# A change to a kernel

A Trainium2 kernel in Tile. Each change is traced through the code before it is run; then its result is given, and at the end why.

## The inputs

From the reference program:

~~~python
D_MODEL = 1024
BATCH = 1
SEQ = 4096
DEPTH = 1
HEAD_DIM = 64
SB_HEADS = 8
SW_HEADS = 8
SW_KV_HEADS = 2
SB_WIDTH = SB_HEADS * HEAD_DIM
SW_WIDTH = SW_HEADS * HEAD_DIM
SW_KV_WIDTH = SW_KV_HEADS * HEAD_DIM
MIX_WIDTH = SB_WIDTH + SW_WIDTH
WINDOW = 128
BLOCK = 128
RMS_EPS = 1e-6
NEG_INF = -1e30
IN_SPLIT_SIZES = (SB_WIDTH, SB_WIDTH, SB_WIDTH, SB_WIDTH, SW_WIDTH, SW_KV_WIDTH, SW_KV_WIDTH, SW_WIDTH)
IN_WIDTH = 4 * SB_WIDTH + 2 * SW_WIDTH + 2 * SW_KV_WIDTH
kernel_name = "hymba_stickbreak_swa_sink_adaln"
_drawn_inputs = setup_inputs
def setup_inputs(seed: int = 0) -> dict:
    key = jax.random.key(seed)
    ks = jax.random.split(key, 11)
    D = D_MODEL
    x = jax.random.normal(ks[0], (BATCH, SEQ, D), jnp.float32)
    c = jax.random.normal(ks[1], (BATCH, D), jnp.float32)
    w_ada = jax.random.normal(ks[2], (DEPTH, D, 3 * D), jnp.float32) * (0.5 * D ** -0.5)
    b_ada = jax.random.normal(ks[3], (DEPTH, 3 * D), jnp.float32) * 0.01
    norm_g = 1.0 + 0.01 * jax.random.normal(ks[4], (DEPTH, D), jnp.float32)
    w_in = jax.random.normal(ks[5], (DEPTH, D, IN_WIDTH), jnp.float32) * (D ** -0.5)
    sinks = jax.random.normal(ks[6], (DEPTH, SW_HEADS), jnp.float32) * 0.5
    w_out = jax.random.normal(ks[7], (DEPTH, MIX_WIDTH, D), jnp.float32) * (MIX_WIDTH ** -0.5)
    final_g = 1.0 + 0.01 * jax.random.normal(ks[8], (D,), jnp.float32)
    return {"x": x, "c": c, "w_ada": w_ada, "b_ada": b_ada, "norm_g": norm_g,
            "w_in": w_in, "sinks": sinks, "w_out": w_out, "final_g": final_g}
def setup_inputs(seed=0):
    import zlib
    import numpy as np
    out = dict(_drawn_inputs(seed))
    spreads = {}
    factors = {'b_ada': 8.0, 'norm_g': 8.0, 'sinks': 200.0, 'final_g': 200.0}
    for name, (base, spread) in spreads.items():
        noise = np.random.default_rng([zlib.crc32(name.encode()), seed]).standard_normal(out[name].shape)
        drawn = base * np.exp(spread * noise) if base else spread * noise
        out[name] = __import__('jax').numpy.asarray(drawn.astype(out[name].dtype))
    for name, factor in factors.items():
        out[name] = (out[name] * factor).astype(out[name].dtype)
    return out
~~~

## The kernel

This version passes the check below.

~~~python
from contextlib import ExitStack
import concourse.bass as bass
import concourse.tile as tile
from concourse import mybir
from concourse._compat import with_exitstack
F32 = mybir.dt.float32
F16 = mybir.dt.float16
BF16 = mybir.dt.bfloat16
I32 = mybir.dt.int32
AF = mybir.ActivationFunctionType
ALU = mybir.AluOpType
PSUM = bass.MemoryType.PSUM
DRAM = bass.MemoryType.DRAM
D = 1024
KD = D // 128
NCH = 26
VCH = (8, 9, 10, 11, 21)
SBQ, SBK, SBV, SBG, SWQ, SWK, SWV, SWG = 0, 4, 8, 12, 16, 20, 21, 22
T = 512
NB = T // 128
EPS = 1e-6
HS = 16.0
WS = 1024.0
PROJ = 1.0 / (HS * WS)
YS = 1.0 / 16.0
OUTS = 1.0 / (YS * WS)
NEG = -1e30
OORD = (4, 5, 6, 7, 0, 1, 2, 3)
TICK = 5200.0
LAG, LAG2, TAIL = 7000.0, 2000.0, 3500.0
PASSES = ((0, 0), (0, 1), (1, 0))
class Ring:
    def __init__(self, pool, n):
        self.pool, self.n, self.at = pool, n, {}
    def tile(self, shape, dtype, tag=None, name=None):
        if tag is None:
            return self.pool.tile(shape, dtype, name=name)
        i = self.at.get(tag, 0)
        self.at[tag] = i + 1
        return self.pool.tile(shape, dtype, tag=f"{tag}{i % self.n}", name=name)
class Kern:
    def __init__(self, tc, x, c, w_ada, b_ada, norm_g, w_in, sinks, w_out, final_g, out):
        self.tc, self.nc = tc, tc.nc
        self.x, self.c, self.w_ada, self.b_ada, self.norm_g = x[0], c, w_ada[0], b_ada, norm_g
        self.w_in, self.sinks, self.w_out, self.final_g, self.out = w_in[0], sinks, w_out[0], final_g, out[0]
        self.S = self.x.shape[0]
        self.NS = self.S // T
        self.general = False
    def open_const(self, ctx):
        tc, nc = self.tc, self.nc
        p = ctx.enter_context(tc.tile_pool(name="const", bufs=1))
        self.const = p
        d = ctx.enter_context(tc.tile_pool(name="dram", bufs=1, space=DRAM))
        self.wsc = {i: d.tile([128, KD, 2, 128], F16, name=f"wsc{i}") for i in range(NCH) if i not in VCH}
        self.ident = p.tile([128, 128], F32, name="ident")
        self.wo = p.tile([128, KD, 2, D], F16, name="wo")
        self.wv = p.tile([128, KD, 2, 640], F16, name="wv")
        self.bias = p.tile([128, 256], BF16, name="bias")
        self.d1 = p.tile([128, 4, 256], BF16, name="d1")
        self.ones = p.tile([128, 1], F32, name="ones")
        self.fg = p.tile([128, D], F32, name="fg")
        self.a16 = p.tile([128, KD], F32, name="a16")
        self.s16 = p.tile([128, KD], F32, name="s16")
        self.sink = p.tile([128, 8], F32, name="sink")
        self.nsink = p.tile([128, 8], F32, name="nsink")
        self.mh = p.tile([128, 1], F32, name="mh")
        self.alive = p.tile([128, 4], F32, name="alive")
    def open_work(self, ctx, sfx, bufs):
        self.P = {}
        for nm, n in bufs.items():
            kw = dict(space=PSUM) if nm in ("mm", "z", "pv") else {}
            self.P[nm] = Ring(ctx.enter_context(self.tc.tile_pool(name=nm + sfx, bufs=1, **kw)), n)
    def f32t(self):
        return self.P["f"].tile([128, D], F32, tag="f", name="f")
    def mm(self):
        return self.P["mm"].tile([128, 512], F32, tag="mm", name="mm")
    def setup_small(self):
        nc = self.nc
        P = self.P
        rows = P["f"].tile([40, 128], F32, tag="f", name="rows")
        nc.sync.dma_start(out=rows[0:8, :], in_=self.c.rearrange("o (k p) -> (o k) p", p=128))
        nc.sync.dma_start(out=rows[8:16, :], in_=self.norm_g.rearrange("o (k p) -> (o k) p", p=128))
        nc.sync.dma_start(out=rows[16:40, :], in_=self.b_ada.rearrange("o (k p) -> (o k) p", p=128))
        nc.gpsimd.memset(self.ident, 0.0)
        nc.gpsimd.affine_select(out=self.ident, in_=self.ident, pattern=[[-1, 128]],
                                compare_op=ALU.not_equal, fill=1.0, base=0, channel_multiplier=1)
        nc.vector.memset(self.mh, -0.5)
        nc.vector.memset(self.ones, 1.0)
        nc.vector.memset(self.alive, 0.0)
        ps = self.mm()
        nc.tensor.transpose(ps[:, 0:40], rows[:, :], self.ident[0:40, 0:40])
        col = self.const.tile([128, 40], F32, name="col")
        nc.vector.tensor_copy(col, ps[:, 0:40])
        cond = self.const.tile([128, KD], F32, name="cond")
        nc.scalar.activation(cond, col[:, 0:8], AF.Sigmoid)
        nc.vector.tensor_tensor(out=cond, in0=cond, in1=col[:, 0:8], op=ALU.mult)
        self.col, self.cond = col, cond
    def mod_part(self, which, k, st):
        nc = self.nc
        acc = self.fg
        ck = self.cond[:, k:k + 1]
        if k == 0:
            nc.vector.tensor_scalar(out=acc, in0=st, scalar1=ck, scalar2=None, op0=ALU.mult)
        else:
            nc.vector.scalar_tensor_tensor(out=acc, in0=st, scalar=ck, in1=acc, op0=ALU.mult, op1=ALU.add)
    def mod_load(self, which, k, st):
        self.nc.sync.dma_start(out=st, in_=self.w_ada[k * 128:(k + 1) * 128, which * D:(which + 1) * D])
    def mod_cols(self, which):
        nc = self.nc
        ps = self.P["pv"].tile([128, 512], F32, tag="pv", name="modps")
        for j in range(KD):
            nc.tensor.matmul(out=ps[:, j:j + 1], lhsT=self.fg[:, j * 128:(j + 1) * 128], rhs=self.ones[:, 0:1],
                             start=True, stop=True)
        mod = self.const.tile([128, KD], F32, name=f"mod{which}")
        o = 16 + which * KD
        nc.vector.tensor_tensor(out=mod, in0=ps[:, 0:KD], in1=self.col[:, o:o + KD], op=ALU.add)
        return mod
    def setup_x0(self):
        nc = self.nc
        stage = self.wo.rearrange("p m e n -> p m (e n)").bitcast(F32)
        xs = [self.x_load(self.x[b * 128:(b + 1) * 128, :]) for b in range(2)]
        for k in range(KD):
            self.mod_load(1, k, stage[:, k])
        xs += [self.x_load(self.x[b * 128:(b + 1) * 128, :]) for b in range(2, NB)]
        xT = self.P["hT"].tile([128, KD, T], F32, tag="hT", name="xT")
        for t in xs[:2]:
            self.x_norm(t)
        self.run_later(9)
        for k in range(KD):
            self.mod_part(1, k, stage[:, k])
            self.mod_load(0, k, stage[:, k])
        for t in xs[2:]:
            self.x_norm(t)
        self.run_later(9)
        scale = self.mod_cols(1)
        nc.vector.tensor_scalar(out=self.a16, in0=scale, scalar1=1.0, scalar2=HS, op0=ALU.add, op1=ALU.mult)
        nc.vector.tensor_tensor(out=self.a16, in0=self.a16, in1=self.col[:, 8:16], op=ALU.mult)
        for k in range(KD):
            ps = self.mm()
            for b in range(NB):
                nc.tensor.transpose(ps[:, b * 128:(b + 1) * 128], xs[b][:, k * 128:(k + 1) * 128], self.ident)
            nc.scalar.activation(xT[:, k, :], ps, AF.Identity, scale=self.a16[:, k:k + 1])
        self.stage_load()
        self.stage_load()
        self.stage_load()
        for k in range(KD):
            self.mod_part(0, k, stage[:, k])
        shift = self.mod_cols(0)
        self.stage_split()
        nc.vector.tensor_scalar(out=self.s16, in0=shift, scalar1=HS, scalar2=None, op0=ALU.mult)
        self.spare = xT
        hT = self.hT[0] = self.P["hT"].tile([128, KD, 2, T], F16, tag="hT", name="hT")
        for k in range(KD):
            nc.scalar.activation(hT[:, k, 0, :], xT[:, k, :], AF.Identity, bias=self.s16[:, k:k + 1])
            nc.vector.scalar_tensor_tensor(out=hT[:, k, 1, :], in0=xT[:, k, :], scalar=self.s16[:, k:k + 1],
                                           in1=hT[:, k, 0, :], op0=ALU.add, op1=ALU.subtract)
    def setup_masks(self):
        nc = self.nc
        nc.sync.dma_start(out=self.sink, in_=self.sinks.to_broadcast([128, 8]))
        nc.vector.tensor_scalar(out=self.nsink, in0=self.sink, scalar1=-1.0, scalar2=None, op0=ALU.mult)
        rel = self.P["y32"].tile([128, 256], F32, tag="y32", name="rel")
        nc.gpsimd.iota(rel, pattern=[[-1, 256]], base=128, channel_multiplier=1,
                       allow_small_or_imprecise_dtypes=True)
        nc.vector.tensor_scalar(out=self.bias, in0=rel, scalar1=-1.0, scalar2=None, op0=ALU.mult)
        nc.gpsimd.affine_select(out=self.bias, in_=self.bias, pattern=[[-1, 256]], compare_op=ALU.is_ge,
                                fill=NEG, base=128, channel_multiplier=1)
        nc.gpsimd.affine_select(out=self.bias, in_=self.bias, pattern=[[1, 256]], compare_op=ALU.is_ge,
                                fill=NEG, base=-1, channel_multiplier=-1)
        nc.gpsimd.memset(self.d1, 1.0)
        nc.gpsimd.affine_select(out=self.d1, in_=self.d1, pattern=[[0, 4], [1, 256]], compare_op=ALU.is_ge,
                                fill=0.0, base=-128, channel_multiplier=-1)
    def setup_wo_items(self):
        nc = self.nc
        st = {}
        def load(i):
            if i >= 2 * KD:
                return
            t = st[i] = self.spare.rearrange("p (a b) t -> p a (b t)", b=2)[:, i % 4, :]
            if i < KD:
                self.mod_load(2, i, t)
            else:
                nc.sync.dma_start(out=t, in_=self.w_out[(i - KD) * 128:(i - KD + 1) * 128, :])
        def gates(i):
            self.mod_part(2, i, st.pop(i))
        def bcast():
            gb = st["gb"] = self.fg
            for k in range(KD):
                sl = gb[:, k * 128:(k + 1) * 128]
                nc.vector.scalar_tensor_tensor(out=sl, in0=self.ident, scalar=self.col[:, 32 + k:33 + k], in1=sl,
                                               op0=ALU.mult, op1=ALU.add)
            ones = self.f32t()[:, 0:128]
            nc.vector.memset(ones, 1.0)
            self.later(5, lambda: spread(ones))
        def spread(ones):
            gb = st["gb"]
            pss = [self.mm(), self.mm()]
            for n in range(2):
                nc.tensor.matmul(out=pss[n], lhsT=ones, rhs=gb[:, n * 512:(n + 1) * 512], start=True, stop=True)
            for n in range(2):
                nc.vector.tensor_scalar(out=gb[:, n * 512:(n + 1) * 512], in0=pss[n], scalar1=WS, scalar2=None,
                                        op0=ALU.mult)
        def wo(i):
            t = st.pop(i)
            m = i - KD
            nc.gpsimd.tensor_tensor(out=t, in0=t, in1=st["gb"], op=ALU.mult)
            nc.scalar.activation(self.wo[:, m, 0, :], t, AF.Copy)
            nc.gpsimd.tensor_tensor(out=self.wo[:, m, 1, :], in0=t, in1=self.wo[:, m, 0, :], op=ALU.subtract)
        def first():
            for i in range(3):
                load(i)
        def step(i):
            load(i + 3)
            gates(i) if i < KD else wo(i)
        out = [(0.0, first)] + [(0.0, lambda i=i: step(i)) for i in range(KD)] + [(0.0, bcast)]
        out += [(0.0, lambda: None)] * 3 + [(0.0, lambda i=i: step(i)) for i in range(KD, 2 * KD)]
        return out + [(0.0, self.load_fg)]
    def stage_load(self):
        if self.spos[0] < len(self.sorder):
            c = self.sorder[self.spos[0]]
            self.spos[0] += 1
            st = self.f32t().rearrange("p (k n) -> p k n", n=128)
            self.nc.sync.dma_start(out=st, in_=self.w_in[:, c * 128:(c + 1) * 128].rearrange("(k p) n -> p k n", p=128))
            self.staged.append(st)
    def stage_split(self):
        nc = self.nc
        if self.spos[1] >= self.spos[0]:
            return
        c = self.sorder[self.spos[1]]
        self.spos[1] += 1
        st = self.staged.pop(0)
        if SBV <= c < SBV + 4:
            dst = self.wv[:, :, :, (c - SBV) * 128:(c - SBV + 1) * 128]
        elif c == SWV:
            dst = self.wv[:, :, :, 512:640]
        else:
            dst = self.wq[(0, c)] = self.P["w"].tile([128, KD, 2, 128], F16, tag="w", name="w")
        nc.scalar.activation(dst[:, :, 0, :], st, AF.Copy, scale=WS)
        nc.vector.scalar_tensor_tensor(out=dst[:, :, 1, :], in0=st, scalar=WS, in1=dst[:, :, 0, :],
                                       op0=ALU.mult, op1=ALU.subtract)
        if c not in VCH:
            nc.sync.dma_start(out=self.wsc[c][:], in_=dst)
    def w_prefetch(self, s, c):
        t = self.wq[(s, c)] = self.P["w"].tile([128, KD, 2, 128], F16, tag="w", name="w")
        self.nc.scalar.dma_start(out=t, in_=self.wsc[c][:])
    def load_fg(self):
        self.nc.sync.dma_start(out=self.fg, in_=self.final_g.unsqueeze(0).to_broadcast([128, D]))
    def rinv(self, ssq):
        nc = self.nc
        r = self.P["sm"].tile([128, 1], F32, tag="r", name="r")
        nc.gpsimd.tensor_scalar(out=r, in0=ssq, scalar1=1.0 / D, scalar2=EPS, op0=ALU.mult, op1=ALU.add)
        nc.gpsimd.tensor_tensor(out=r, in0=r, in1=self.mh, op=ALU.pow)
        return r
    def x_load(self, src):
        xt = self.f32t()
        self.nc.sync.dma_start(out=xt, in_=src)
        return xt
    def ssq(self, xt):
        junk = self.P["h32"].tile([128, D], BF16, tag="h32", name="junk")
        ssq = self.P["sm"].tile([128, 1], F32, tag="ssq", name="ssq")
        self.nc.scalar.activation(junk, xt, AF.Square, accum_out=ssq)
        return self.rinv(ssq)
    def x_norm(self, xt):
        r = self.ssq(xt)
        self.later(2, lambda: self.nc.vector.tensor_scalar(out=xt, in0=xt, scalar1=r, scalar2=None, op0=ALU.mult))
    def later(self, n, fn):
        if self.general:
            fn()
        else:
            self.deferred.append([n, fn])
    def run_later(self, n=1):
        todo = self.deferred
        self.deferred = []
        for d in todo:
            d[0] -= n
            if d[0] <= 0:
                d[1]()
            else:
                self.deferred.append(d)
    def x_items(self, s, row0):
        nc = self.nc
        st = {}
        def load(g):
            for b in (2 * g, 2 * g + 1):
                st[b] = self.x_load(self.x[bass.ds(row0 + b * 128, 128), :])
        def norm(g):
            for b in (2 * g, 2 * g + 1):
                self.x_norm(st[b])
        def tr(g, k):
            if g == 0 and k == 0:
                self.hT[s] = self.P["hT"].tile([128, KD, 2, T], F16, tag="hT", name="hT")
            hT = self.hT[s]
            ps = self.mm()
            for j in range(2):
                for i in range(2):
                    kk = k + j
                    nc.tensor.transpose(ps[:, j * 256 + i * 128: j * 256 + (i + 1) * 128],
                                        st[2 * g + i][:, kk * 128:(kk + 1) * 128], self.ident)
            h = self.P["h32"].tile([128, 2, 256], F32, tag="h32", name="h32")
            for j in range(2):
                kk = k + j
                nc.scalar.activation(h[:, j, :], ps[:, j * 256:(j + 1) * 256], AF.Identity,
                                     bias=self.s16[:, kk:kk + 1], scale=self.a16[:, kk:kk + 1])
            cols = slice(g * 256, (g + 1) * 256)
            nc.vector.tensor_copy(hT[:, k:k + 2, 0, cols], h)
            nc.gpsimd.tensor_tensor(out=hT[:, k:k + 2, 1, cols], in0=h, in1=hT[:, k:k + 2, 0, cols], op=ALU.subtract)
        out = []
        for g in range(2):
            out.append(([(0.0, lambda g=g: load(g))], [(0.0, lambda g=g: norm(g))],
                        [(440.0, lambda g=g, k=k: tr(g, k)) for k in range(0, KD, 2)]))
        return out
    def chunk_items(self, s, c, evac):
        nc = self.nc
        st = {}
        items = []
        def part(k0):
            if k0 == 0:
                st["ps"] = self.mm()
                self.advance_w(s)
            elif k0 == 4 and s == 0 and self.spos[1] < 11:
                self.advance_w(s)
            w, hT, ps = self.wq[(s, c)], self.hT[s], st["ps"]
            for k in range(k0, k0 + 2):
                for i, (a, b) in enumerate(PASSES):
                    nc.tensor.matmul(out=ps, lhsT=w[:, k, a, :], rhs=hT[:, k, b, :],
                                     start=(k == 0 and i == 0), stop=(k == KD - 1 and i == 2))
            if k0 == KD - 2:
                evac(ps)
                del self.wq[(s, c)]
        for k0 in range(0, KD, 2):
            items.append((1300.0, lambda k0=k0: part(k0)))
        return items
    def split_heads(self, ps, dst, scale=(PROJ, PROJ)):
        nc = self.nc
        a, b = scale
        nc.scalar.activation(dst[0:64, 0], ps[0:64], AF.Copy, scale=a)
        nc.scalar.activation(dst[64:128, 1], ps[64:128], AF.Copy, scale=b)
        nc.vector.scalar_tensor_tensor(out=dst[64:128, 0], in0=ps[0:64], scalar=a, in1=dst[0:64, 0],
                                       op0=ALU.mult, op1=ALU.subtract)
        nc.vector.scalar_tensor_tensor(out=dst[0:64, 1], in0=ps[64:128], scalar=b, in1=dst[64:128, 1],
                                       op0=ALU.mult, op1=ALU.subtract)
    def evac_q(self, s, pair):
        def f(ps):
            nc = self.nc
            t = self.P["q"].tile([128, 2, 2, T], F16, tag="q", name="q")
            h = 2 * (pair - 4)
            self.split_heads(ps, t[:, 0], (PROJ, PROJ) if pair < 4 else (PROJ * 2.0 ** (h - 2), PROJ * 2.0 ** (h - 1)))
            nc.sync.dma_start(out=t[0:64, 1], in_=t[64:128, 0])
            nc.sync.dma_start(out=t[64:128, 1], in_=t[0:64, 0])
            self.q[(s, pair)] = t
        return f
    def evac_k(self, s, pair, pool):
        def f(ps):
            t = self.P[pool].tile([128, 2, T], F16, tag=pool, name=pool)
            self.split_heads(ps, t)
            self.k[(s, pair)] = t
        return f
    def evac_g(self, s, pair):
        def f(ps):
            nc = self.nc
            t = self.P["gs"].tile([128, T], F32, tag="gs", name="gs")
            nc.scalar.activation(t, ps, AF.Sigmoid, scale=PROJ)
            nc.vector.scalar_tensor_tensor(out=t, in0=ps, scalar=PROJ * YS / WS, in1=t, op0=ALU.mult, op1=ALU.mult)
            self.g[(s, pair)] = t
        return f
    def v_items(self, s, blk0):
        nc = self.nc
        st = {}
        def evac(ps, tb, cols):
            if tb not in st:
                st[tb] = self.v[blk0 + tb] = self.P["v"].tile([128, 2, 640], F16, tag="v", name="v")
            else:
                self.vready.add(blk0 + tb)
            t = st[tb]
            nc.scalar.activation(t[:, 0, cols], ps, AF.Copy, scale=PROJ)
            nc.vector.scalar_tensor_tensor(out=t[:, 1, cols], in0=ps, scalar=PROJ, in1=t[:, 0, cols],
                                           op0=ALU.mult, op1=ALU.subtract)
        def part(tb, k0):
            if k0 == 0:
                st["ps"] = self.mm()
            hT, ps = self.hT[s], st["ps"]
            for k in range(k0, k0 + 2):
                for i, (b, a) in enumerate(PASSES):
                    nc.tensor.matmul(out=ps, lhsT=hT[:, k, b, tb * 128:(tb + 1) * 128], rhs=self.wv[:, k, a, 0:512],
                                     start=(k == 0 and i == 0), stop=(k == KD - 1 and i == 2))
            if k0 == KD - 2:
                evac(ps, tb, slice(0, 512))
        def shared(tb):
            hT = self.hT[s]
            if tb == 0:
                st["sw"] = self.mm()
            ps = st["sw"][:, tb * 128:(tb + 1) * 128]
            for k in range(KD):
                for i, (b, a) in enumerate(PASSES):
                    nc.tensor.matmul(out=ps, lhsT=hT[:, k, b, tb * 128:(tb + 1) * 128], rhs=self.wv[:, k, a, 512:640],
                                     start=(k == 0 and i == 0), stop=(k == KD - 1 and i == 2))
            if tb == NB - 1:
                for b in range(NB):
                    evac(st["sw"][:, b * 128:(b + 1) * 128], b, slice(512, 640))
        items = []
        for tb in range(NB):
            items.append([(1300.0, lambda tb=tb, k0=k0: part(tb, k0)) for k0 in range(0, KD, 2)])
        items.append([(1350.0, lambda tb=tb: shared(tb)) for tb in range(NB)])
        return items
    def att_s1(self, s, pair, g, st):
        nc = self.nc
        P = self.P
        sw = pair >= 4
        kkey = (s, 4) if sw else (s, pair)
        kt, q = self.k[kkey], self.q[(s, pair)]
        kp = self.kp[4 if sw else pair]
        z = P["z"].tile([128, 4, 256], F32, tag="z", name="z")
        for h in range(2):
            kh = (pair - 4) // 2 if sw else h
            for i in range(2):
                qb = 2 * g + i
                cols = slice(qb * 128, (qb + 1) * 128)
                o = z[:, h * 2 + i, :]
                if qb == 0:
                    for j in range(2):
                        nc.tensor.matmul(out=o[:, 0:128], lhsT=q[:, j, h, cols], rhs=kp[:, kh, :],
                                         start=(j == 0), stop=(j == 1))
                    for j in range(2):
                        nc.tensor.matmul(out=o[:, 128:256], lhsT=q[:, j, h, cols], rhs=kt[:, kh, 0:128],
                                         start=(j == 0), stop=(j == 1))
                else:
                    for j in range(2):
                        nc.tensor.matmul(out=o, lhsT=q[:, j, h, cols], rhs=kt[:, kh, (qb - 1) * 128:(qb + 1) * 128],
                                         start=(j == 0), stop=(j == 1))
        if g == 0 and (not sw or pair == 7):
            nc.sync.dma_start(out=kp, in_=kt[:, :, T - 128:T])
        if not sw:
            nb = P["nb"].tile([128, 4, 256], F32, tag="nb", name="nb")
            be = P["beta"].tile([128, 4, 256], F32, tag="beta", name="beta")
            nc.scalar.activation(nb, z, AF.Sigmoid, scale=-0.125)
            nc.scalar.activation(be, z, AF.Sigmoid, scale=0.125)
            nc.gpsimd.affine_select(out=be[:, :, 128:256], in_=be[:, :, 128:256], pattern=[[0, 4], [-1, 128]],
                                    compare_op=ALU.is_ge, fill=0.0, base=-1, channel_multiplier=1)
            d1 = self.d1.rearrange("p u n -> p (u n)")[:, ::-1]
            nbf = nb.rearrange("p u n -> p (u n)")[:, ::-1]
            nc.vector.tensor_tensor_scan(out=nbf, data0=nbf, data1=d1, initial=1.0, op0=ALU.mult, op1=ALU.max)
            if self.general:
                nc.vector.tensor_copy(self.carry[:, 2 * g:2 * g + 2, 2 * pair:2 * pair + 2].rearrange("p i h -> p h i"),
                                      nb[:, :, 0].rearrange("p (h i) -> p h i", i=2))
            elif s * NB + 2 * g >= 2:
                nc.vector.tensor_tensor(out=self.alive, in0=self.alive, in1=nb[:, :, 0], op=ALU.max)
            nc.vector.tensor_tensor(out=be[:, :, 0:255], in0=be[:, :, 0:255], in1=nb[:, :, 1:256], op=ALU.mult)
            w = be
        else:
            sp = P["nb"].tile([128, 4, 256], F32, tag="nb", name="sp")
            p = P["beta"].tile([128, 4, 256], F32, tag="beta", name="p")
            nm = P["sm"].tile([128, 4], F32, tag="nm", name="nm")
            sm = P["sm"].tile([128, 4], F32, tag="smm", name="smm")
            es = P["sm"].tile([128, 4], F32, tag="es", name="es")
            h0 = (pair - 4) * 2
            first = (s == 0 and g == 0 and not self.general)
            for u in range(4):
                h = h0 + u // 2
                c0 = 128 if (first and u % 2 == 0) else 0
                bias = self.bias0 if (self.general and g == 0 and u % 2 == 0) else self.bias
                nc.vector.tensor_tensor_reduce(out=sp[:, u, c0:256], in0=z[:, u, c0:256], in1=bias[:, c0:256],
                                               scale=-2.0 ** -(h + 1), scalar=self.nsink[:, h:h + 1], op0=ALU.add, op1=ALU.min,
                                               accum_out=nm[:, u:u + 1])
            for u in range(4):
                c0 = 128 if (first and u % 2 == 0) else 0
                if c0:
                    nc.gpsimd.memset(p[:, u, 0:128], 0.0)
                nc.scalar.activation(p[:, u, c0:256], sp[:, u, c0:256], AF.Exp, scale=-1.0, bias=nm[:, u:u + 1],
                                     accum_out=sm[:, u:u + 1])
            sk = self.sink[:, h0:h0 + 2].unsqueeze(2).to_broadcast([128, 2, 2])
            nc.vector.tensor_tensor(out=es.rearrange("p (a b) -> p a b", b=2), in0=nm.rearrange("p (a b) -> p a b", b=2),
                                    in1=sk, op=ALU.add)
            nc.scalar.activation(es, es, AF.Exp)
            nc.vector.tensor_tensor(out=sm, in0=sm, in1=es, op=ALU.add)
            nc.vector.reciprocal(sm, sm)
            for u in range(4):
                nc.gpsimd.tensor_scalar(out=p[:, u, :], in0=p[:, u, :], scalar1=sm[:, u:u + 1], scalar2=1.0,
                                        op0=ALU.mult, op1=ALU.mult)
            w = p
        st["w32"] = w.rearrange("p u n -> p (u n)")
    def split_w(self, st):
        nc = self.nc
        w = st["w32"]
        t = st["w"] = self.P["w16"].tile([128, 2, D], F16, tag="w16", name="w16")
        nc.scalar.activation(t[:, 0], w, AF.Copy, scale=WS)
        nc.vector.scalar_tensor_tensor(out=t[:, 1], in0=w, scalar=WS, in1=t[:, 0], op0=ALU.mult, op1=ALU.subtract)
    def att_s2(self, st):
        wT = st["wT"] = self.P["wT"].tile([128, 2, KD, 128], F16, tag="wT", name="wT")
        for e in range(2):
            self.nc.sync.dma_start_transpose(out=wT[:, e], in_=st["w"][:, e, :])
    def att_s3(self, s, pair, g, st, blk0):
        nc = self.nc
        sw = pair >= 4
        wT = st["wT"].rearrange("p e (h c) n -> p e h (c n)", h=2)
        pv = self.P["pv"].tile([128, 256], F32, tag="pv", name="pv")
        b = blk0 + 2 * g
        for n, (vb, c0, c1, o0) in enumerate(((b, 128, 384, 0), (b - 1, 0, 128, 0), (b + 1, 384, 512, 128))):
            v = self.v[vb]
            for i, (a, e) in enumerate(PASSES):
                for h in range(2):
                    vc = 512 + (pair - 4) // 2 * 64 if sw else pair * 128 + h * 64
                    nc.tensor.matmul(out=pv[h * 64:(h + 1) * 64, o0:o0 + c1 - c0], lhsT=v[:, a, vc:vc + 64],
                                     rhs=wT[:, e, h, c0:c1], start=(n == 0 and i == 0), stop=(n == 2 and i == 2),
                                     skip_group_check=True)
        cols = slice(g * 256, (g + 1) * 256)
        if self.general and not sw:
            nc.vector.tensor_copy(self.acc[:, pair, cols], pv)
            return
        self.gate(s, pair, g, pv)
    def gate(self, s, pair, g, pv):
        nc = self.nc
        if g == 0:
            self.yT[(s, pair)] = self.P["yT"].tile([128, 2, T], F16, tag="yT", name="yT")
        y = self.yT[(s, pair)]
        cols = slice(g * 256, (g + 1) * 256)
        y32 = self.P["y32"].tile([128, 256], F32, tag="y32", name="y32")
        nc.vector.tensor_tensor(out=y32, in0=pv, in1=self.g[(s, pair)][:, cols], op=ALU.mult)
        nc.vector.tensor_copy(y[:, 0, cols], y32)
        nc.gpsimd.tensor_tensor(out=y[:, 1, cols], in0=y32, in1=y[:, 0, cols], op=ALU.subtract)
    def o_items(self, s, tb, row0):
        nc = self.nc
        st = {}
        items = []
        rows = bass.ds(row0 + tb * 128, 128)
        def norm(xt):
            r = self.ssq(xt)
            self.later(2, lambda: store(xt, r))
        def store(xt, r):
            nc.vector.scalar_tensor_tensor(out=xt, in0=xt, scalar=r, in1=self.fg, op0=ALU.mult, op1=ALU.mult)
            nc.sync.dma_start(out=self.out[rows, :], in_=xt)
        def part(n, ms):
            if n == 0 and ms[0] == OORD[0]:
                st["x"] = self.f32t()
                nc.sync.dma_start(out=st["x"], in_=self.x[rows, :])
            if ms[0] == OORD[0]:
                st[n] = self.mm()
            ps = st[n]
            for m in ms:
                y = self.yT[(s, m)]
                for i, (a, b) in enumerate(PASSES):
                    nc.tensor.matmul(out=ps, lhsT=y[:, a, tb * 128:(tb + 1) * 128],
                                     rhs=self.wo[:, m, b, n * 512:(n + 1) * 512],
                                     start=(m == OORD[0] and i == 0), stop=(m == OORD[-1] and i == 2))
            if ms[-1] == OORD[-1]:
                xt = st["x"]
                sl = slice(n * 512, (n + 1) * 512)
                nc.vector.scalar_tensor_tensor(out=xt[:, sl], in0=ps, scalar=OUTS, in1=xt[:, sl],
                                               op0=ALU.mult, op1=ALU.add)
                if n == 1:
                    self.later(1, lambda: norm(xt))
        items = []
        for n in range(2):
            groups = [OORD[0:2], OORD[2:4], OORD[4:6], OORD[6:7], OORD[7:8]]
            items.append([(650.0 * len(ms), lambda n=n, ms=ms: part(n, ms)) for ms in groups])
        return items
    def o_block(self, s, tb, row0):
        return [it for half in self.o_items(s, tb, row0) for it in half]
    def advance_w(self, s):
        if s == 0 and self.spos[1] < len(self.sorder):
            self.stage_load()
            self.stage_split()
        elif s != "G" and self.wpos < len(self.worder):
            self.w_prefetch(*self.worder[self.wpos])
            self.wpos += 1
    def main(self):
        nc = self.nc
        NS = self.NS
        self.hT, self.q, self.k, self.g, self.v, self.yT, self.wq = {}, {}, {}, {}, {}, {}, {}
        self.kp = [self.P["kp"].tile([128, 2, 128], F16, name=f"kp{i}") for i in range(5)]
        order = [SWK] + [SWG + p for p in range(4)] + [SWQ + p for p in range(4)]
        for p in range(4):
            order += [SBK + p, SBQ + p, SBG + p]
        self.worder = [(s, c) for s in range(1, NS) for c in order]
        self.sorder = [SWK, SWG, SWG + 1, SWG + 2, SBV, SWG + 3, SBV + 1, SWQ, SBV + 2, SBV + 3, SWV] + order[6:]
        self.spos, self.staged = [0, 0], []
        self.wpos = 0
        self.vready, self.deferred = {-1}, []
        self.setup_small()
        self.setup_masks()
        for i in range(5):
            nc.gpsimd.memset(self.kp[i], 0.0)
        v0 = self.P["v"].tile([128, 2, 640], F16, tag="v", name="v")
        nc.gpsimd.memset(v0, 0.0)
        self.v[-1] = v0
        self.setup_x0()
        self.stage_load()
        self.stage_split()
        fill = []
        ticks = []
        self.groups = []
        extra = []
        def add(items, after=-1):
            for ns, f in items:
                fill.append((ns, f, after))
                if extra and len(fill) % 3 == 0:
                    fill.append((0.0, extra.pop(0)[1], -1))
        def pair_groups(s, pair):
            for g in range(2):
                self.groups.append((len(fill), s, pair, g))
        last_group = {}
        for s in range(NS):
            add(self.chunk_items(s, SWK, self.evac_k(s, 4, "ksw")))
            for p in range(4):
                add(self.chunk_items(s, SWG + p, self.evac_g(s, 4 + p)))
            vi = self.v_items(s, s * NB)
            add(self.chunk_items(s, SWQ, self.evac_q(s, 4)))
            pair_groups(s, 4)
            nv = 5 if s else 3
            vo = [0, 1, 4, 2, 3]
            for i in vo[:nv]:
                add(vi[i])
            if s == 0:
                extra += self.setup_wo_items()
            for p in range(1, 4):
                add(self.chunk_items(s, SWQ + p, self.evac_q(s, 4 + p)))
                pair_groups(s, 4 + p)
                if s > 0:
                    add(self.o_block(s - 1, p - 1, (s - 1) * T), last_group[s - 1])
                elif p < 3:
                    add(vi[vo[2 + p]])
            if s > 0:
                add(self.o_block(s - 1, 3, (s - 1) * T), last_group[s - 1])
            xi = self.x_items(s + 1, (s + 1) * T) if s + 1 < NS else []
            for p in range(4):
                chunks = [self.chunk_items(s, SBK + p, self.evac_k(s, p, "ksb")),
                          self.chunk_items(s, SBQ + p, self.evac_q(s, p)),
                          self.chunk_items(s, SBG + p, self.evac_g(s, p))]
                for j, ch in enumerate(chunks):
                    for it in ch:
                        add([it])
                    pg = p - (1 if s == 0 else 0)
                    if xi and pg in (0, 1) and j == 2:
                        add(xi[pg][0])
                    if xi and pg in (1, 2) and j == 0:
                        add(xi[pg - 1][1])
                pair_groups(s, p)
                if xi and pg in (1, 2):
                    add(xi[pg - 1][2])
            assert not extra
            last_group[s] = len(self.groups) - 1
        for t0 in range(0, NB, 2):
            halves = [h for tb in (t0, t0 + 1) for h in self.o_items(NS - 1, tb, (NS - 1) * T)]
            for h in halves:
                add(h[:-1], len(self.groups) - 3)
            for h in halves:
                add(h[-1:], len(self.groups) - 2 + t0 // 2)
        G = self.groups
        state = [dict() for _ in G]
        nt = 2 * len(G) + 4
        done_s3 = [-1]
        def run_tick(t):
            g = t // 2
            if t % 2 == 1:
                if g < len(G):
                    self.split_w(state[g])
                    self.later(2, lambda: self.att_s2(state[g]))
                return
            if g >= 2:
                _, s, p, gg = G[g - 2]
                self.att_s3(s, p, gg, state[g - 2], s * NB)
                state[g - 2] = None
                done_s3[0] = g - 2
            if g < len(G):
                _, s, p, gg = G[g]
                self.att_s1(s, p, gg, state[g])
        def ready(t, i):
            g = t // 2
            ok = True
            if t % 2 == 0:
                ok = g >= len(G) or G[g][0] <= i
                if g >= 2:
                    _, s, p, gg = G[g - 2]
                    ok = ok and (s * NB + 2 * gg + 1) in self.vready
            return ok
        start = [0.0]
        for ns, _, _ in fill:
            start.append(start[-1] + ns)
        pr = [start[G[2 * n][0]] + (LAG if G[2 * n][2] >= 4 else LAG2) for n in range(len(G) // 2)]
        pr.append(pr[-1] + 4 * TAIL)
        due = [pr[j // 4] + (j % 4) * min(TICK, (pr[j // 4 + 1] - pr[j // 4]) / 4.0) for j in range(2 * len(G))]
        due += [pr[-1] + TAIL * j for j in range(nt - len(due))]
        t = 0
        for i, (ns, f, after) in enumerate(fill):
            while done_s3[0] < after or (t < nt and due[t] <= start[i] and ready(t, i)):
                if done_s3[0] < after:
                    self.run_later(9)
                run_tick(t)
                t += 1
            if ns:
                self.run_later()
            f()
        while t < nt:
            self.run_later(9)
            run_tick(t)
            t += 1
        while self.deferred:
            self.run_later(9)
    def reach_flag(self):
        nc = self.nc
        m = self.P["sm"].tile([128, 1], F32, tag="ssq", name="am")
        nc.vector.tensor_reduce(out=m, in_=self.alive, op=ALU.max, axis=mybir.AxisListType.X)
        ps = self.mm()
        nc.tensor.transpose(ps[0:1, 0:128], m, self.ident)
        nc.vector.tensor_reduce(out=m[0:1], in_=ps[0:1, 0:128], op=ALU.max, axis=mybir.AxisListType.X)
        self.flag = self.const.tile([1, 1], I32, name="flag")
        nc.vector.tensor_scalar(out=self.flag, in0=m[0:1], scalar1=0.0, scalar2=None, op0=ALU.is_gt)
    def older(self, qb, idx):
        nc = self.nc
        P = self.P
        kt = P["kv"].tile([128, 8, 128], F16, tag="ko", name="ko")
        vt = P["kv"].tile([128, 2, 512], F16, tag="vo", name="vo")
        nc.sync.dma_start(out=kt, in_=self.kd[bass.ds(idx, 1)].rearrange("o p h n -> (o p) h n"))
        nc.sync.dma_start(out=vt, in_=self.vd[bass.ds(idx, 1)].rearrange("o p j n -> (o p) j n"))
        z = P["z"].tile([128, 8, 128], F32, tag="z", name="zo")
        for h in range(8):
            for j in range(2):
                nc.tensor.matmul(out=z[:, h, :], lhsT=self.q[("G", h // 2)][:, j, h % 2, qb * 128:(qb + 1) * 128],
                                 rhs=kt[:, h, :], start=(j == 0), stop=(j == 1))
        st = {"w": P["w16"].tile([128, 2, D], F16, tag="w16", name="w16o")}
        for e in range(2):
            nb = P["nb"].tile([128, 4, 129], F32, tag="nb", name="nbo")
            be = P["beta"].tile([128, 4, 128], F32, tag="beta", name="beo")
            d1 = P["d1"].tile([128, 4, 129], F32, tag="d1", name="d1o")
            zz = z[:, 4 * e:4 * e + 4, :]
            cr = self.carry[:, qb, 4 * e:4 * e + 4]
            nc.vector.memset(d1, 0.0)
            nc.vector.tensor_copy(d1[:, :, 128], cr)
            nc.vector.memset(nb, 0.0)
            nc.scalar.activation(nb[:, :, 0:128], zz, AF.Sigmoid, scale=-0.125)
            nc.scalar.activation(be, zz, AF.Sigmoid, scale=0.125)
            nbf = nb.rearrange("p u n -> p (u n)")[:, ::-1]
            d1f = d1.rearrange("p u n -> p (u n)")[:, ::-1]
            nc.vector.tensor_tensor_scan(out=nbf, data0=nbf, data1=d1f, initial=1.0, op0=ALU.mult, op1=ALU.max)
            nc.vector.tensor_copy(cr, nb[:, :, 0])
            nc.vector.tensor_tensor(out=be, in0=be, in1=nb[:, :, 1:129], op=ALU.mult)
            w, t = be.rearrange("p u n -> p (u n)"), st["w"][:, :, 512 * e:512 * e + 512]
            nc.scalar.activation(t[:, 0], w, AF.Copy, scale=WS)
            nc.vector.scalar_tensor_tensor(out=t[:, 1], in0=w, scalar=WS, in1=t[:, 0], op0=ALU.mult, op1=ALU.subtract)
        self.att_s2(st)
        wT = st["wT"]
        pv = P["pv"].tile([128, 4, 128], F32, tag="pv", name="pvo")
        for p in range(4):
            for i, (a, b) in enumerate(PASSES):
                for h in range(2):
                    c = (2 * p + h) * 64
                    nc.tensor.matmul(out=pv[h * 64:(h + 1) * 64, p, :], lhsT=vt[:, a, c:c + 64],
                                     rhs=wT[:, b, 2 * p + h, :], start=(i == 0), stop=(i == 2), skip_group_check=True)
        acc = self.acc[:, :, qb * 128:(qb + 1) * 128]
        nc.vector.tensor_tensor(out=acc, in0=pv, in1=acc, op=ALU.add)
    def run_general(self, ctx):
        tc, nc = self.tc, self.nc
        NS = self.NS
        self.general = True
        self.open_work(ctx, "g", dict(f=3, hT=1, w=2, q=4, ksb=1, ksw=1, kp=1, v=4, nb=1, beta=1, w16=1, wT=1, gs=5,
                                      h32=1, y32=1, yT=8, sm=4, d1=1, kv=1, gp=1, mm=4, z=1, pv=2))
        dp = ctx.enter_context(tc.tile_pool(name="dramg", bufs=1, space=DRAM))
        nblk = NS * NB + 3
        self.kd = dp.tile([nblk, 128, 8, 128], F16, name="kd")
        self.vd = dp.tile([nblk, 128, 2, 512], F16, name="vd")
        gp = self.P["gp"]
        self.acc = gp.tile([128, 4, T], F32, name="acc")
        self.carry = gp.tile([128, NB, 8], F32, name="carry")
        self.bias0 = gp.tile([128, 256], BF16, name="bias0")
        vprev = gp.tile([128, 2, 640], F16, name="vprev")
        self.kp = [self.P["kp"].tile([128, 2, 128], F16, name=f"kpg{i}") for i in range(5)]
        for t in self.kp + [vprev]:
            nc.vector.memset(t, 0.0)
        nc.vector.tensor_copy(self.bias0, self.bias)
        nc.vector.memset(self.bias0[:, 0:128], NEG)
        zero = self.P["f"].tile([128, 1024], F16, tag="f", name="zero")
        nc.vector.memset(zero, 0.0)
        for i in range(3):
            nc.sync.dma_start(out=self.kd[i], in_=zero.rearrange("p (h n) -> p h n", n=128))
            nc.sync.dma_start(out=self.vd[i], in_=zero.rearrange("p (j n) -> p j n", n=512))
        def run(items):
            for _, f in items:
                f()
        with tc.For_i(0, NS, 1) as s:
            self.hT, self.q, self.k, self.g, self.v, self.yT, self.wq = {}, {}, {}, {}, {}, {}, {}
            row0 = s * T
            def chunk(c, evac):
                self.w_prefetch("G", c)
                run(self.chunk_items("G", c, evac))
            def attend(pair):
                for g in range(2):
                    st = {}
                    self.att_s1("G", pair, g, st)
                    self.split_w(st)
                    self.att_s2(st)
                    self.att_s3("G", pair, g, st, 0)
            for g in self.x_items("G", row0):
                for it in g:
                    run(it)
            self.v[-1] = vprev
            for it in self.v_items("G", 0):
                run(it)
            for tb in range(NB):
                nc.sync.dma_start(out=self.vd[bass.ds(s * NB + (tb + 3), 1)].rearrange("o p j n -> (o p) j n"),
                                  in_=self.v[tb][:, :, 0:512])
            chunk(SWK, self.evac_k("G", 4, "ksw"))
            for p in range(4):
                chunk(SWQ + p, self.evac_q("G", 4 + p))
                chunk(SWG + p, self.evac_g("G", 4 + p))
                attend(4 + p)
            for p in range(4):
                chunk(SBK + p, self.evac_k("G", p, "ksb"))
                kt = self.k[("G", p)]
                for tb in range(NB):
                    nc.sync.dma_start(
                        out=self.kd[bass.ds(s * NB + (tb + 3), 1), :, 2 * p:2 * p + 2, :].rearrange(
                            "o p h n -> (o p) h n"),
                        in_=kt[:, :, tb * 128:(tb + 1) * 128])
                chunk(SBQ + p, self.evac_q("G", p))
                chunk(SBG + p, self.evac_g("G", p))
                attend(p)
            with tc.For_i(0, s * NB + 2, 1) as jj:
                for qb in range(NB):
                    idx = nc.s_assert_within(s * NB - jj + (qb + 1), 0, NS * NB + 2,
                                             skip_runtime_bounds_check_because="jj is at most s * NB + 1")
                    self.older(qb, idx)
            for p in range(4):
                for g in range(2):
                    self.gate("G", p, g, self.acc[:, p, g * 256:(g + 1) * 256])
            for tb in range(NB):
                run(self.o_block("G", tb, row0))
            nc.vector.tensor_copy(vprev, self.v[NB - 1])
            nc.vector.tensor_copy(self.bias0, self.bias)
BUFS = dict(f=4, hT=2, w=3, q=2, ksb=2, ksw=1, kp=1, v=5, nb=1, beta=1, w16=1, wT=2, gs=5, h32=2, y32=1, yT=12, sm=2,
            mm=4, z=1, pv=2)
def finish(tc, kn):
    reach = tc.nc.values_load(kn.flag[0:1, 0:1], min_val=0, max_val=1)
    with tc.If(reach > 0):
        with ExitStack() as gctx:
            kn.run_general(gctx)
@with_exitstack
def body(ctx, tc, x, c, w_ada, b_ada, norm_g, w_in, sinks, w_out, final_g, out):
    kn = Kern(tc, x, c, w_ada, b_ada, norm_g, w_in, sinks, w_out, final_g, out)
    kn.open_const(ctx)
    with ExitStack() as wctx:
        kn.open_work(wctx, "", BUFS)
        with tc.manual_schedule():
            kn.main()
            kn.reach_flag()
    finish(tc, kn)
_INS = ["x", "c", "w_ada", "b_ada", "norm_g", "w_in", "sinks", "w_out", "final_g"]
def kernel(**inputs):
    import numpy as _np
    import concourse.bacc as _bacc
    from concourse.bass_utils import run_bass_kernel_spmd as _run
    nc = _bacc.Bacc("TRN2", target_bir_lowering=False, num_devices=1)
    arrays, args = {}, []
    for name in _INS:
        a = _np.ascontiguousarray(inputs[name])
        arrays[f"in_{name}_dram"] = a
        args.append(nc.dram_tensor(f"in_{name}_dram", a.shape, mybir.dt.from_np(a.dtype), kind="ExternalInput").ap())
    args.append(nc.dram_tensor("out_0_dram", tuple(inputs["x"].shape), F32, kind="ExternalOutput").ap())
    with tile.TileContext(nc) as tc:
        body(tc, *args)
    r = _run(nc, [arrays], core_ids=[0])
    return r.results[0]["out_0_dram"]
~~~

## The check

Each version is built for the chip and then run in the instruction-level simulator with its race detector on. The run must end, and the outputs must be finite and agree with the reference within bounds. A version can fail by a data race, a semaphore race, a deadlock, NaN or inf, wrong values, a read of memory that it has not written, or a refusal by the build. The simulator fills memory that was never written with NaN and refuses most reads of bytes that still belong to an earlier tile. Tile gives a tile its slot at its first write; tiles of one tag take their slots in the order in which the code first writes them, while other ready work may be reordered; a deadlock over slots is found when the kernel is built.

## Change 1, to the kernel above

~~~diff
--- before.py
+++ after.py
@@ -662,6 +662,8 @@
             if g < len(G):
                 _, s, p, gg = G[g]
                 self.att_s1(s, p, gg, state[g])
+                if g == len(G) - 1:
+                    self.later(8, self.reach_flag)
         def ready(t, i):
             g = t // 2
             ok = True
@@ -698,7 +700,7 @@
         nc = self.nc
         m = self.P["sm"].tile([128, 1], F32, tag="ssq", name="am")
         nc.vector.tensor_reduce(out=m, in_=self.alive, op=ALU.max, axis=mybir.AxisListType.X)
-        ps = self.mm()
+        ps = self.P["pv"].tile([128, 512], F32, tag="pv", name="reach")
         nc.tensor.transpose(ps[0:1, 0:128], m, self.ident)
         nc.vector.tensor_reduce(out=m[0:1], in_=ps[0:1, 0:128], op=ALU.max, axis=mybir.AxisListType.X)
         self.flag = self.const.tile([1, 1], I32, name="flag")
@@ -839,7 +841,6 @@
         kn.open_work(wctx, "", BUFS)
         with tc.manual_schedule():
             kn.main()
-            kn.reach_flag()
     finish(tc, kn)
 _INS = ["x", "c", "w_ada", "b_ada", "norm_g", "w_in", "sinks", "w_out", "final_g"]
 def kernel(**inputs):
~~~

### Trace

1. The hunks in order.
 - `run_tick`: at the even tick with `g == len(G) - 1`, after `att_s1`, `self.later(8, self.reach_flag)` is queued.
 - `reach_flag`: the transpose target moves from `self.mm()` (tags mm0..mm3) to `self.P["pv"].tile([128, 512], F32, tag="pv", name="reach")` (tags pv0, pv1; 2 KiB, one bank).
 - `body`: the call after `kn.main()` goes.

2. Is `reach_flag` called exactly once before `finish` reads `kn.flag`? G has 8 slices × 8 pairs × 2 = 128 groups, so g = 127 and t = 254; nt = 260. Even ticks run while t < nt, by the fill loop or by the final `while t < nt`. Entry [8, fn] is decremented by `run_later`; `while self.deferred: self.run_later(9)` drains the rest. `self.general` is False in main, so it is not called inline. `self.flag` is set once, inside `manual_schedule`.

3. Is `alive` final when the deferred call runs? Writers: the memset in `setup_small`, and `att_s1` for non-sw pairs with `s * NB + 2 * g >= 2`. Group 127 is s=7, pair 3, g=1: its `tensor_tensor(out=self.alive, ...)` is issued within `att_s1`, before `later`. No group follows. So the reduce reads the final maximum, a RAW dependency on the same engine that Tile tracks.

4. Where in the sequence does it run? After tick 254 come tick 255 (`split_w`, then `later(2, att_s2)`), 256 (`att_s3` of 126), 257 (g=128, nothing), 258 (`att_s3` of 127), 259. Tail fill entries have after = 125 for t0=0 and t0=2 heads, then 126 and 127 for last parts. `run_later()` subtracts 1 per fill item with ns; before a forced tick it subtracts 9. Thus reach may run among the tail items or before tick 256 or 258.
 Could `att_s2` for 127 be missed? It is appended at 255 and run by later calls; this is unchanged by the added entry, since each entry counts separately.

5. Does the count of `later` change other deferrals? `run_later` rebuilds the list; calling `d[1]()` appends nothing from `reach_flag`. Order is otherwise as before.

6. pv slots. Ring index i % 2 over tag pv: modps twice (0,1), then att_s3 groups 0..127, one each. At reach time, groups through 125 have allocated when before tick 256: 2 + 126 = 128 allocations, reach takes pv0, group 126 pv1, group 127 pv0. If after 256: reach pv1, 127 pv0. Does reach's slot wait on something that waits on it? The former occupant is an `att_s3` tile whose reader is the `gate` multiply, issued earlier in code order. Reach's reader is the VectorE reduce issued right after it. No cycle. `manual_schedule` keeps code order, and every release precedes in program order. `pv` tile [128,256] against [128,512]: both pad to one bank, and modps already used [128,512] there, so no growth.

7. `ssq` tag: m takes ring sm, n=2, tag ssq0/ssq1. Now other `ssq` tiles follow it: `ssq()` in the tail o_items `norm`, then `rinv`. Before, reach came last. Could m take a slot whose previous reader is later in the code? The prior occupant is a `ssq` tile; its last reader is `rinv`'s `nc.gpsimd.tensor_scalar(out=r, in0=ssq...)`, issued inside `ssq()` itself, so already issued. m's own readers are all issued inside `reach_flag`. No held tile is overrun. The r tag is separate and unaffected.

8. Operands. `nc.tensor.transpose(ps[0:1, 0:128], m, self.ident)`: m [128,1], fp32, unchanged shape; output at partition 0. Rewriting `m[0:1]` after the transpose reads m is WAR across engines; Tile tracks it. `is_gt` into I32 is unchanged. The reduce reads only `ps[0:1, 0:128]`, which the transpose wrote; the rest of the bank is unread.

9. Does a transpose disturb accumulation bits? It owns its whole bank while live; the open `pv` groups of another tile sit in the other bank, and the tail's mm banks are separate. Next `att_s3` in that bank opens with `start=(n == 0 and i == 0)`, the first matmul for each 64-row half, whose quadrants are disjoint. n=0 covers 256 columns with bits cleared over the bank. Later pieces accumulate as before.

10. `const` tile `flag` is created mid-stream in a bufs=1 pool under its own name; nothing else writes it. `finish` reads it after the pools of `wctx` close, but `const` lives on `ctx`. The `mm` ring also shifts: its last allocation is gone, nothing follows. Later `If` loads it with Tile's wait.

11. Riskiest access: the early read of `alive`, closed by `if g == len(G) - 1` standing after `self.att_s1(...)`. The pv slot closes by the gate's earlier issue. No fault found; the forecast is a pass.

Verdict before the run: it passes the check (chance of passing: 93 in 100).

### Result

The version passed the check.

## Why change 1 passed

A near version deadlocked:

~~~text
DeadlockException: Deadlock detected!
Tile mm_17308 (needed by I-17309, InstMatmult from kernel.py::540) is waiting for a slot of tag 'mm3' of pool 'mm' (bufs=1); all of that tag's slots are held by mm_17227.
If the tiles on a line above must be live at the same time, raise bufs= for their tag or give some of them another tag.
  line 857, in kernel: with tile.TileContext(nc) as tc:
~~~

From that version to this one:

~~~diff
--- before.py
+++ after.py
@@ -701,5 +701,5 @@
         m = self.P["sm"].tile([128, 1], F32, tag="ssq", name="am")
         nc.vector.tensor_reduce(out=m, in_=self.alive, op=ALU.max, axis=mybir.AxisListType.X)
-        ps = self.mm()
+        ps = self.P["pv"].tile([128, 512], F32, tag="pv", name="reach")
         nc.tensor.transpose(ps[0:1, 0:128], m, self.ident)
         nc.vector.tensor_reduce(out=m[0:1], in_=ps[0:1, 0:128], op=ALU.max, axis=mybir.AxisListType.X)
~~~

The rule comes from the code and the build message: a slot taken in code order must be freed by instructions that do not wait behind the taker. In the tail, `add(h[:-1], len(self.groups) - 3)` opens four halves, each with `st[n] = self.mm()`, and only the later `add(h[-1:], ...)` closes them. All four tags mm0 to mm3 are then held at once.

The deferred flag code falls into this stretch. `ready` holds tick 252 back until `G[126][0]`, the index of the first head item, and `done_s3[0] < after` then forces the ticks through 254 before that item. The count of 8 therefore expires before the eighth head item: two halves open, two to come. With `self.mm()` the flag tile takes the third tag, the third half the fourth, and the fourth half wraps to the first half's tag. That fits the message: a matmul's tile waits for `mm3`, held by `mm_17227`, the first half, whose closing items come later. The code gives that half `mm3`: 331 mm tiles precede it (9 in the setup, 2 in `spread`, 26 in each of 8 slices, 56 in `x_items`, 56 in the earlier `o_items`), and 331 % 4 is 3.

`self.P["pv"].tile([128, 512], F32, tag="pv", name="reach")` keeps the mm ring at four. In the pv ring, each earlier `att_s3` tile has its last reader, the multiply in `gate`, issued inside the same `att_s3` call, so the flag tile's wait can end. In the kernel before the change, the call after `kn.main()` protected `self.mm()`: every half was closed by then.

The trace in hindsight. The forecast was right. Step 6 decided it: 2 + 126 = 128 earlier pv allocations give pv0, and each occupant's reader in `gate` is already issued. 

Step 4 left the place of the flag code open, among the tail items or before tick 256 or 258, where the code fixes it before the eighth head item, and it never asked what four open mm halves would do there; step 11 ranked the early read of `alive` above the slot choice. "`manual_schedule` keeps code order" in step 6: the near version's deadlock agrees with it. The pass settles, for build and simulator, the doubts about the pv slot, the `ssq` slot and the `flag` tile. On a chip: not run.

To carry over. When a deferred piece of code that takes a tile from a rotating ring is moved into the middle of other work, count the ring's tiles still open at that point, and check that each one's last reader is issued before the ring wraps onto its tag.
